# A change to a kernel

A Trainium2 kernel in Tile. Each change is traced through the code before it is run; then its result is given, and at the end why.

## The inputs

From the reference program:

~~~python
D_MODEL = 1024
BATCH = 1
SEQ = 1024
DEPTH = 1
PLE_DIM = 256
SB_HEADS = 8
SB_HEAD_DIM = 64
SB_WIDTH = SB_HEADS * SB_HEAD_DIM
SB_BLOCK = 128
ML_HEADS = 4
ML_HEAD_DIM = 128
ML_WIDTH = ML_HEADS * ML_HEAD_DIM
ML_CHUNK = 128
CONV_WIDTH = 4
PEER_HEADS = 8
PEER_KEYS = 128
PEER_EXPERTS = PEER_KEYS * PEER_KEYS
PEER_QDIM = 256
PEER_HALF = PEER_QDIM // 2
PEER_TOPK = 16
PEER_BLOCK = 128
ALPHA = (2.0 * DEPTH) ** 0.25
BETA = (8.0 * DEPTH) ** -0.25
LN_EPS = 1e-5
IN_SIZES = (SB_WIDTH, SB_WIDTH, SB_WIDTH, ML_WIDTH, ML_WIDTH, ML_WIDTH, ML_WIDTH, ML_HEADS, ML_HEADS, D_MODEL, D_MODEL)
IN_WIDTH = sum(IN_SIZES)
kernel_name = 'hybrid_stickbreak_mlstm_peer_deepnorm'
_first_inputs = setup_inputs
~~~

The reference program's inputs, by name, type and shape:

~~~text
x: float32 [1, 1024, 1024]
p: float32 [1, 1, 1024, 256]
ln0_g: float32 [1024]
ln0_b: float32 [1024]
w_in: float32 [1, 1024, 5640]
b_igate: float32 [1, 4]
b_fgate: float32 [1, 4]
conv_w: float32 [1, 4, 1024]
conv_b: float32 [1, 1024]
w_branch_sb: float32 [1, 512, 1024]
w_branch_ml: float32 [1, 512, 1024]
w_out: float32 [1, 1024, 1024]
ln1_g: float32 [1, 1024]
ln1_b: float32 [1, 1024]
peer_wq: float32 [1, 1024, 2048]
peer_k1: float32 [1, 128, 128]
peer_k2: float32 [1, 128, 128]
peer_u: float32 [1, 16384, 1024]
peer_v: float32 [1, 16384, 1024]
w_ple_gate: float32 [1, 1024, 1024]
w_ple: float32 [1, 256, 1024]
ln2_g: float32 [1, 1024]
ln2_b: float32 [1, 1024]
~~~

## The kernel

This version passes the check below. Parts that the changes do not touch are left out, as marked.

~~~python
import math
from contextlib import ExitStack
from itertools import chain
import concourse.bass as bass
import concourse.tile as tile
from concourse import mybir
from concourse._compat import with_exitstack
from concourse.masks import make_identity
F32 = mybir.dt.float32
F32R = mybir.dt.float32r
U32 = mybir.dt.uint32
U16 = mybir.dt.uint16
AF = mybir.ActivationFunctionType
OP = mybir.AluOpType
AX = mybir.AxisListType
D = 1024
S = 1024
P = 128
NTB = S // P
NH = 8
NM = 4
NE = 16384
ALPHA = 2.0 ** 0.25
LN_EPS = 1e-5
NEG = -(2.0 ** 100)
LOW = -3.0e38
ROW_US = 1.15
CD = 20
ED = 1
K = 6
ORDER = [(0, 1), (2, 3, 4)]
NC4 = 4
NR4 = 2
NC2 = 7
NCS = 7
RANKS = [(0, 0, 1, 16), (16, 1, 2, 8), (24, 2, 3, 5), (29, 3, 4, 4), (33, 4, 5, 3), (36, 5, 8, 2), (42, 8, 16, 1)]
NC50 = 50
STEP = 32768.0
def _classes():
    r, to = [], 0
    for lo in range(0, 16, 4):
        blocks = []
        for a0 in range(lo + 4):
            b0, b1 = lo // (a0 + 1), (lo + 4) // (a0 + 1)
            if b0 == b1:
                continue
            of, first, _, nb = [x for x in RANKS if x[1] <= a0 < x[2]][0]
            if blocks and blocks[-1][3] == a0 and blocks[-1][4:6] == (b0, b1) and blocks[-1][6] == (nb, first):
                blocks[-1] = blocks[-1][:3] + (a0 + 1,) + blocks[-1][4:]
            else:
                blocks.append((to, of + (a0 - first) * nb + b0, a0, a0 + 1, b0, b1, (nb, first)))
            to += b1 - b0
        r.append((blocks, to))
    return r
CLASSES = _classes()
BLOCKS = [(0, 1), (2, 3, 4), (5, 6, 7)]
DENSE = (3, 4, 7)
OFF = (0, 256, 0)
HOTS = "DAAD"
RATES = {"mix": 1.0, "branch": 1.0, "keys": 1.0, "choose": 1.0, "last": 1.0, "dense": 1.0}
FAST = {0}
FASTQ = {0}
SLOTS = 5
W = 384
TABLES = {AF.Exp: "natural_log_exp_and_others", AF.Ln: "natural_log_exp_and_others",
          AF.Sigmoid: "sigmoid_and_others", AF.Gelu: "gelu_and_others"}
class Merge:
    def __init__(self, *gens):
        self.live = [[0.0, i, g] for i, g in enumerate(gens)]
    def __iter__(self):
        now = 0.0
        while self.live:
            e = min(self.live, key=lambda x: x[:2])
            try:
                e[0] += next(e[2])
            except StopIteration:
                self.live.remove(e)
                continue
            t = min(x[0] for x in self.live)
            yield max(0.0, t - now)
            now = max(now, t)
class Stream:
    def __init__(self, load, split, ahead):
        self.items, self.load, self.split, self.ahead = [], load, split, ahead
        self.n, self.raw, self.out = 0, [], []
    def get(self, ap):
        assert self.items[self.n][0] is ap
        while len(self.out) < len(self.items) and len(self.out) <= self.n + 1:
            while len(self.raw) < len(self.items) and len(self.raw) <= self.n + self.ahead:
                self.raw.append(self.load(self.items[len(self.raw)][0]))
            i = len(self.out)
            self.out.append(self.split(self.raw[i]) if self.items[i][1] else [self.raw[i]])
        self.n += 1
        return self.out[self.n - 1]
@with_exitstack
def body(ctx: ExitStack, tc: tile.TileContext, a, out):
    nc = tc.nc
    sb = ctx.enter_context(tc.tile_pool(name="sb", bufs=1))
    ps = ctx.enter_context(tc.tile_pool(name="ps", bufs=1, space=bass.MemoryType.PSUM))
    dr = ctx.enter_context(tc.tile_pool(name="dr", bufs=1, space=bass.MemoryType.DRAM))
    vec, pe, pool, dma = nc.vector, nc.tensor, nc.gpsimd, nc.sync
    def order(after, before, kind=mybir.DependencyClass.NoSync):
        tc.add_manual_dep(after.ins, before.ins.name,
                          mybir.DependencyInfo(kind, mybir.DependencyReason.DATA), reason="order")
    class Chain:
        def __init__(self, depth):
            self.depth, self.past, self.gate = depth, [], None
        def __getattr__(self, op):
            def f(*args, **kw):
                x = getattr(vec, op)(*args, **kw)
                if self.gate:
                    order(x, self.gate, mybir.DependencyClass.Sync)
                self.past.append(x)
                if len(self.past) > self.depth:
                    order(x, self.past.pop(0), mybir.DependencyClass.Sync)
                return x
            return f
    class Act:
        table = load = None
        used = []
        def activation(self, o, i, f, **kw):
            want = TABLES.get(f)
            if want and want != self.table:
                self.load, self.table = nc.scalar.preload_act_table_set(want), want
                for x in self.used:
                    order(self.load, x)
                self.used = []
            x = nc.scalar.activation(o, i, f, **kw)
            if want:
                order(x, self.load)
                self.used.append(x)
        def loose(self, o, i, f):
            x = nc.scalar.activation(o, i, f)
            if self.table not in (None, TABLES[f]):
                order(nc.scalar.preload_act_table_set(self.table), x)
        def copy(self, o, i):
            nc.scalar.activation(o, i, AF.Copy)
    act = Act()
    def T(shape, dt, tag, bufs=1):
        return sb.tile(shape, dt, name=tag, tag=tag, bufs=bufs)
    def PT(tag, shape=(P, 512)):
        return ps.tile(list(shape), F32, name=tag, tag=tag, bufs={"g": 4, "z": 2, "m": 2}[tag])
    def c6(name, shape=(P, 4, W), dt=F32):
        return sb.tile(list(shape), dt, name=name, tag="c6", bufs=8)
    def c4(name, shape=(P, D)):
        return sb.tile(list(shape), F32, name=name, tag="c4", bufs=NC4)
    def r4(name):
        return sb.tile([P, D], F32, name=name, tag="r4", bufs=NR4)
    def c2(name, shape=(P, 512), dt=F32):
        return sb.tile(list(shape), dt, name=name, tag="c2", bufs=NC2)
    def csel(name, shape=(P, 512)):
        return sb.tile(list(shape), F32, name=name, tag="cs", bufs=NCS)
    first = [c4("xt") for _ in BLOCKS[0]]
    for j, xt in enumerate(first):
        dma.dma_start(xt, a["x"][j * P:(j + 1) * P, :])
    ident = T([P, P], F32, "ident")
    make_identity(nc, ident)
    identr = T([P, P], F32R, "identr")
    vec.tensor_copy(identr, ident)
    nident = T([P, P], F32, "nident")
    vec.tensor_scalar(nident, ident, -1.0, None, op0=OP.mult)
    qz = T([P, 2, 2, P], F32, "qz")
    vec.memset(qz, 0.0)
    alf = T([P, P], F32, "alf")
    vec.tensor_scalar(alf, ident, ALPHA, None, op0=OP.mult)
    zero = c2("zero")
    vec.memset(zero, 0.0)
    zrow = T([36, P], F32, "zrow")
    vec.memset(zrow, 0.0)
    ones4 = zrow[0:NM]
    vec.memset(ones4, 1.0)
    tmp = c2("tmp")
    pool.affine_select(tmp[:, :P], zero[:, :P], pattern=[[-1, P]], compare_op=OP.is_gt, fill=NEG, base=0,
                       channel_multiplier=1)
    maskz = T([P, P], F32R, "maskz")
    vec.tensor_copy(maskz, tmp[:, :P])
    tmp = c2("tmp")
    pool.affine_select(tmp[:, :P], zero[:, :P], pattern=[[1, P]], compare_op=OP.is_ge, fill=NEG, base=0,
                       channel_multiplier=-1)
# ... lines 180 to 182 left out
    for blocks, _ in CLASSES:
        for to, src, a0, a1, b0, b1, (nb, _) in blocks:
            pool.iota(posn[:, to:to + (a1 - a0) * (b1 - b0)], pattern=[[nb, a1 - a0], [1, b1 - b0]], base=src,
                      channel_multiplier=0, allow_small_or_imprecise_dtypes=True)
    vec.tensor_scalar(posn, posn, STEP, None, op0=OP.mult)
    iota128 = T([P, P], F32, "iota128")
    pool.iota(iota128, pattern=[[1, P]], base=0, channel_multiplier=0, allow_small_or_imprecise_dtypes=True)
    convw = T([P, 8, 4], F32, "convw")
    dma.dma_start(convw, a["convw"])
# ... lines 192 to 202 left out
    dma.dma_start(k12, a["k12"])
    def split(src, hi, lo):
        act.activation(hi, src, AF.Copy)
        vec.tensor_tensor(lo, src, hi, op=OP.subtract)
    def load_piece(ap):
        wf = T([P] + list(ap.shape[1:]), F32, "wf", 8)
        dma.dma_start(wf, ap)
        return wf
    def split_piece(wf):
        if wf.shape[1] == 2:
            hl = [T([P, 2, 512], F32R, "wf", 8) for _ in range(2)]
            split(wf, *hl)
            return hl
        halves = []
        for i in range(2):
            halves.append([c2("hl", (P, 4, P), F32R) for _ in range(2)])
            split(wf[:, 4 * i:4 * i + 4, :], *halves[i])
        return halves
    stream = Stream(load_piece, split_piece, 4)
    def mm(o, l, r, first, last):
        if len(l) == 1:
            pe.matmul(o, l[0], r[0], start=first, stop=last)
        else:
            pe.matmul(o, l[0], r[0], start=first, stop=False)
            pe.matmul(o, l[0], r[1], start=False, stop=False)
            pe.matmul(o, l[1], r[0], start=False, stop=last)
    class Plain:
        def __init__(self, *ts):
            self.ts = ts
        def put(self, q, c, src, gb):
            for k in range(4):
                act.activation(self.ts[q][:, k, c], src[:, k, :], AF.Identity, scale=gb[:, 0, 4 * q + k, None],
                               bias=gb[:, 1, 4 * q + k, None])
        def __call__(self, pc):
            return [self.ts[pc // 2][:, pc % 2 * 2:pc % 2 * 2 + 2, :]]
    class Halves:
        def __init__(self):
            self.hl = [[T([P, 4, 2 * P], F32R, "vr", K) for _ in range(2)] for _ in range(2)]
        def put(self, q, c, src, gb):
            split(src, self.hl[0][q][:, :, c], self.hl[1][q][:, :, c])
        def __call__(self, pc):
            i = pc % 2 * 2
            return [t[pc // 2][:, i:i + 2, :] for t in self.hl]
    def gemm(unit, other, blocks, evac, wide, width):
        npc = len(unit)
        acc = [PT("g") for _ in blocks]
        for pc in range(npc):
            w = stream.get(unit[pc])
            o = other(pc)
            for n, b in enumerate(blocks):
                c = slice(b * P, (b + 1) * P)
                for kk in range(2):
                    first, last = pc == 0 and kk == 0, pc == npc - 1 and kk == 1
                    if wide:
                        mm(acc[n], [t[:, kk, c] for t in o], [t[:, kk, :] for t in w], first, last)
                    else:
                        mm(acc[n][:, :width], [t[:, kk, c] for t in w], [t[:, kk, :] for t in o], first, last)
            us = len(blocks) * 8 * (width * 0.4167 + 3) * 1e-3
            if pc < npc - 1:
# ... lines 262 to 265 left out
    def load_ln(i):
        r = []
        for n in "gb":
            src = a[f"ln{i}_{n}"]
            t = T([P, D], F32, f"ln2{n}") if i == 2 else c4(f"ln{n}_")
            dma.dma_start(t, bass.AP(tensor=src.tensor, offset=src.offset, ap=[[0, P], [1, D]]))
            r.append(t)
        return r
    def standard(xt, st, read=None):
        s0, s1, q0, q1, m, v, y, c = (st[:, k:k + 1] for k in range(8))
        halves = [xt[:, k * 512:(k + 1) * 512] for k in range(2)]
        junk = c2("junk")
        if read:
            for h, s in zip(halves, (s0, s1)):
# ... lines 280 to 309 left out
        for _ in range(3):
# ... lines 311 to 319 left out
    def transpose_to(xt, xT, b, gb):
        for q in range(2):
            pt = PT("m")
            for k in range(4):
                pe.transpose(pt[:, k * P:(k + 1) * P], xt[:, (4 * q + k) * P:(4 * q + k + 1) * P], ident)
            xT.put(q, slice(b * P, (b + 1) * P), pt.rearrange("p (k t) -> p k t", k=4), gb)
    h1Ts = T([P, 8, SLOTS * P], F32, "h1T")
# ... lines 327 to 335 left out
    h0d = dr.tile([S, D], F32, name="h0d")
    h1d = dr.tile([S, D], F32, name="h1d")
    kTd = dr.tile([4, P, S], F32, name="kTd")
    vSd = dr.tile([4, P, NTB, P], F32, name="vSd")
    based = dr.tile([S, D], F32, name="based")
    ND = len(DENSE)
    Gd = dr.tile([ND, 8, 2, P, 64, 16], F32, name="Gd")
    def units(name):
        ap = a[name]
        return [[ap[u, pc] for pc in range(ap.shape[1])] for u in range(ap.shape[0])]
    plan = []
    def planned(name, order=None, fast=False):
        us = units(name)
        r = []
        for u in (range(len(us)) if order is None else order):
            stream.items += [(p, fast) for p in us[u]]
            r.append(us[u])
        return r
# ... lines 354 to 377 left out
    def pre(o):
        gb = load_ln(0) if o.i in FAST else None
        o.hT = Halves() if o.i in FAST else Plain(*[c6("hT")[:, :, :o.w] for _ in range(2)])
        xs = first if o.i == 0 else []
        for j in range(o.n):
            r = slice(o.t0 + j * P, o.t0 + (j + 1) * P)
            if o.i == 0:
                if j == 0:
                    for _ in layer_norm(xs, *gb):
                        pass
            else:
                xs.append(c4("xt"))
                dma.dma_start(xs[j], a["x"][r, :])
                standard(xs[j], T([P, 8], F32, "ns", 2), True)
                yield 4.0
            if o.i in FAST:
                dma.dma_start(h0d[r, :], xs[j])
            transpose_to(xs[j], o.hT, j, lnT[:, 0])
            yield 3.0
    def project(o):
        w, t0, hT = o.w, o.t0, o.hT
        rh = hT
        wiff = c2("wiff", (P, 8, 64))
        vec.memset(wiff[:, :, :36], 0.0)
        for c in range(2):
            dma.dma_start(wiff[:, :, 32 * c:32 * c + 4], a["wif"][:, :, 4 * c:4 * c + 4])
        wif = [wiff]
        if o.i in FAST:
            wif = [c2("wifs", (P, 8, 64), F32R) for _ in range(2)]
            split(wiff[:, :, :36], *[t[:, :, :36] for t in wif])
        pg = PT("m")
        for k in range(8):
            mm(pg[:36, :w], [t[:, k, :36] for t in wif], [t[:, k % 2, :] for t in hT(k // 2)], k == 0, k == 7)
        o.g = T([36, W], F32, "ifg", 1)[:, :w]
        F = slice(32, 32 + NM)
        fl = c2("fl")[:, :w]
        vec.tensor_scalar(o.g[0:NM], pg[0:NM, :w], bif[0:NM], None, op0=OP.add)
        vec.tensor_scalar(o.g[F], pg[F, :w], bif[F], None, op0=OP.add)
        act.activation(fl[F], o.g[F], AF.Abs)
        act.activation(fl[F], fl[F], AF.Exp, scale=-1.0)
        act.activation(fl[F], fl[F], AF.Ln, bias=1.0)
        vec.scalar_tensor_tensor(o.g[F], o.g[F], 0.0, fl[F], op0=OP.min, op1=OP.subtract)
        yield 24 * w * 0.42e-3
        o.qT = c6("qT")
        o.vx = T([P, 3, NM, 129], F32, "vx", 1)
        vec.memset(o.vx[:, :, :, 128:129], 1.0)
        def stored(dst, n):
            def f(m, p_):
                t = c2("stored")[:, :n]
                act.activation(t, p_[:, :n], AF.Copy)
                d = dst(m)
                dma.dma_start(d, t if len(d.shape) == 2 else t.rearrange("p (a b) -> p a b", a=4))
            return f
        tb, wm = o.tbs, o.q["main"]
        yield from gemm(wm[0], rh, range(4), stored(lambda m: kTd[m, :, t0:t0 + w], w), False, w)
        yield from gemm(wm[1], rh, range(o.n), stored(
            lambda n: vSd[:, :, tb[n], :].rearrange("a p d -> p a d"), 512), True, 512)
        yield from gemm(wm[2], rh, range(4), lambda m, p_: act.activation(o.qT[:, m, :w], p_[:, :w], AF.Copy),
                        False, w)
    def recurrent(o):
        w, rh, wm = o.w, o.hT, o.q["main"]
        def ev_conv(m, p_):
            raw = c2("raw")
            vec.tensor_copy(raw[:, 0:3], halo[:, m, :])
            act.activation(raw[:, 3:3 + w], p_[:, :w], AF.Copy)
            vec.tensor_copy(halo[:, m, :], raw[:, w:w + 3])
            y = o.cqk[m // 4][:, m % 4, :]
            act.activation(y, raw[:, 3:3 + w], AF.Identity, bias=convb[:, m:m + 1], scale=convw[:, m, 0:1])
            for j in range(1, 4):
                vec.scalar_tensor_tensor(y, raw[:, 3 - j:3 - j + w], convw[:, m, j:j + 1], y,
                                         op0=OP.mult, op1=OP.add)
        o.cqk = [c6("cqk")[:, :, :w] for _ in range(2)]
        yield from gemm(wm[3], rh, range(4), ev_conv, False, w)
        yield from gemm(wm[4], rh, range(4), lambda m, p_: ev_conv(m + 4, p_), False, w)
        o.mo = [csel("mo") for _ in range(o.n)]
        yield from gemm(wm[5], rh, range(o.n), lambda n, p_: act.activation(o.mo[n], p_, AF.Copy), True, 512)
        for m in range(8):
            sg = c2("csg")[:, :w]
            y = o.cqk[m // 4][:, m % 4, :]
            act.activation(sg, y, AF.Sigmoid)
            vec.scalar_tensor_tensor(y, y, 1.0 if m < 4 else 128.0 ** -0.5, sg, op0=OP.mult, op1=OP.mult)
        for n in range(o.n):
            act.activation(o.mo[n], o.mo[n], AF.Sigmoid)
        yield from gemm(wm[6], rh, range(o.n), lambda n, p_: act.activation(
            o.vx[:, n, :, 0:128], p_.rearrange("p (h d) -> p h d", h=NM), AF.Copy), True, 512)
    def attention(o):
        o.os = c6("osT")
        kl = o.t0 + o.w
        work = []
        for pr in range(4):
            for j in range(o.n):
                for e in range(2):
                    nb = o.tbs[j] + 1
                    cs = [(4, nb - 4), (0, 4)] if nb > 4 else [(0, nb)]
                    row = {"pr": pr, "j": j, "e": e, "nb": nb, "carry": 0.0, "done": [], "n": len(cs)}
                    work += [(row, lo, n, i == 0) for i, (lo, n) in enumerate(cs)]
        kv = {}
        def load(pr):
            kt = c4("kt")
            dma.dma_start(kt[:, :kl], kTd[pr, :, :kl])
            vt = c4("vt", (P, NTB, P))
            dma.dma_start(vt[:, :kl // P, :], vSd[pr, :, :kl // P, :])
            kv[pr] = kt, vt
        load(0)
        live = {}
        def s1(k):
            row, lo, n, first = work[k]
            pr, j, e, w = row["pr"], row["j"], row["e"], n * P
            if pr + 1 not in kv and pr < 3:
                load(pr + 1)
            rows = slice(e * 64, e * 64 + 64)
            q = row["q"] = qz[:, (pr * o.n + j) % 2, e, :]
            if first:
                act.activation(q[rows], o.qT[rows, pr, j * P:(j + 1) * P], AF.Copy, scale=0.125)
            pz = PT("z")
            pe.matmul(pz[:, :w], q, kv[pr][0][:, lo * P:lo * P + w], start=True, stop=True)
            if first:
                pe.matmul(pz[:, w - P:w], identr, maskz, start=False, stop=True, skip_group_check=True)
            sp = c2("asp")[:, :w]
            act.activation(sp, pz[:, :w], AF.Abs)
            act.activation(sp, sp, AF.Exp, scale=-1.0)
            act.activation(sp, sp, AF.Ln, bias=1.0)
            rt = c2("art")[:, :w]
            act.activation(rt, pz[:, :w], AF.Relu)
            live[k] = sp, rt
        def s2(k):
            row = work[k][0]
            sp, rt = live[k]
            vec.tensor_tensor_scan(sp[:, ::-1], sp[:, ::-1], rt[:, ::-1], row["carry"], OP.add, OP.add)
            row["carry"] = sp[:, 0:1]
        def s3(k):
            row, lo, n, first = work[k]
            sp = live.pop(k)[0]
            kt = kv[row["pr"]][0]
            pw = PT("m")
            for s in range(n):
                c = slice(s * P, (s + 1) * P)
                last = first and s == n - 1
                pe.matmul(pw[:, c], kt[:, (lo + s) * P:(lo + s + 1) * P], row["q"], start=True, stop=False)
                pe.matmul(pw[:, c], sp[:, c], nident, start=False, stop=not last)
                if last:
                    pe.matmul(pw[:, c], maskz, identr, start=False, stop=True)
            wT = c2("awT")
            act.activation(wT[:, :n * P], pw[:, :n * P], AF.Exp)
            row["done"].append((lo, n, wT))
        def s4(k):
            row = work[k][0]
            if len(row["done"]) < row["n"]:
                return
            rows = slice(row["e"] * 64, row["e"] * 64 + 64)
            po = PT("m")
            i = 0
            vt = kv[row["pr"]][1]
            for lo, n, wT in row["done"]:
                for s in range(n):
                    pe.matmul(po[:, :P], vt[:, lo + s, :], wT[:, s * P:(s + 1) * P],
                              start=i == 0, stop=i == row["nb"] - 1)
                    i += 1
            act.copy(o.os[rows, row["pr"], row["j"] * P:(row["j"] + 1) * P], po[rows, :P])
        N = len(work)
        for k in range(N + 3):
            if k < N:
                s1(k)
            if 0 <= k - 1 < N:
                s2(k - 1)
            if 0 <= k - 2 < N:
                s3(k - 2)
            if 0 <= k - 3 < N:
                s4(k - 3)
            yield 3.0 * (work[min(k, N - 1)][2] * P + 100) / 612
    def mlstm(o):
        li, lf, (mq, mk), vx = o.g[0:NM], o.g[32:32 + NM], o.cqk, o.vx
        for j in range(o.n):
            tsl = slice(j * P, (j + 1) * P)
            mo = o.mo[j]
            R = csel("mR", (P, 4, P))
            bcum, M, nM = (R[0:NM, i, :] for i in (1, 2, 3))
            R = R[0:68, 0, :]
            vec.memset(R, 0.0)
            G = R[0:NM, :]
            vec.tensor_tensor_scan(bcum, lf[:, tsl], zrow[32:32 + NM], 0.0, OP.add, OP.add)
            vec.tensor_tensor(G, li[:, tsl], bcum, op=OP.subtract)
            vec.tensor_tensor_scan(M, G, G, mprev, OP.max, OP.max)
            vec.tensor_scalar(nM, M, -1.0, None, op0=OP.mult)
            vec.tensor_scalar(R[32:32 + NM, :], nM, mprev, None, op0=OP.add)
            vec.tensor_tensor(R[64:64 + NM, :], nM, bcum, op=OP.subtract)
            dg = T([NM, NM], F32, "mdg", 1)
            vec.tensor_tensor(mprev, nM[:, P - 1:P], mprev, op=OP.add)
            vec.tensor_scalar(dg, ident[:NM, :NM], mprev, None, op0=OP.mult)
            vec.tensor_tensor(mprev, bcum[:, P - 1:P], M[:, P - 1:P], op=OP.add)
            pS = PT("m")
            for h in range(NM):
                pe.matmul(pS[:, h * P:(h + 1) * P], mk[:, h, tsl], mq[:, h, tsl], start=True, stop=True)
            sw = c2("msw", (P, NM, P))
            act.activation(sw, pS.rearrange("p (h t) -> p h t", h=NM), AF.Copy)
            yield 3.0
            pc = PT("m")
            pe.transpose(pc[:, :68], R, ident[:68, :68])
            pe.matmul(pc[:, 128:128 + NM], ones4, dg, start=True, stop=True)
            col = T([P, 68], F32, "mcolT", 1)
            vec.tensor_copy(col, pc[:, :68])
            ae = T([P, 3, NM], F32, "mae", 2)
            act.activation(ae[:, 2, :], pc[:, 128:128 + NM], AF.Exp)
            act.activation(ae[:, 0, :], col[:, 32:36], AF.Exp)
            vec.tensor_scalar(ae[:, 1, :], col[:, 64:68], 88.7, None, op0=OP.min)
            act.activation(ae[:, 1, :], ae[:, 1, :], AF.Exp)
            yield 2.0
            pE = PT("m")
            for h in range(NM):
                pe.matmul(pE[:, h * P:(h + 1) * P], identr, maskm, start=True, stop=False)
                pe.matmul(pE[:, h * P:(h + 1) * P], ident[:NM, h:h + 1].to_broadcast([NM, P]), nM,
                          start=False, stop=True)
            E = c2("mE", (P, NM, P))
            for h in range(NM):
                act.activation(E[:, h, :], pE[:, h * P:(h + 1) * P], AF.Exp, bias=col[:, h:h + 1])
            vec.tensor_tensor(sw, E, sw, op=OP.mult)
            yield 3.0
            pK = PT("m")
            for h in range(NM):
                pe.transpose(pK[:, h * P:(h + 1) * P], mk[:, h, tsl], ident)
            kn = c2("mkn", (P, NM, P))
            vec.tensor_tensor(kn, pK.rearrange("p (h e) -> p h e", h=NM),
                              E[:, :, P - 1:P].to_broadcast([P, NM, P]), op=OP.mult)
            yield 2.0
            nd = T([P, NM, 129], F32, "mnd", 1)
            for hp in range(2):
                p1 = PT("m", (P, 2, 129))
                for e in range(2):
                    h = 2 * hp + e
                    pe.matmul(p1[:, e, :], mq[:, h, tsl], Cst[h], start=True, stop=True)
                for e in range(2):
                    h = 2 * hp + e
                    act.activation(nd[:, h, :], p1[:, e, :], AF.Copy, scale=ae[:, 0, h:h + 1])
                yield 1.0
                p2 = PT("m", (P, 2, 129))
                for e in range(2):
                    h = 2 * hp + e
                    pe.matmul(p2[:, e, :], sw[:, h, :], vx[:, j, h, :], start=True, stop=True)
                vec.tensor_tensor(nd[:, 2 * hp:2 * hp + 2, :], nd[:, 2 * hp:2 * hp + 2, :], p2, op=OP.add)
                yield 1.0
                pC = PT("m", (P, 2, 129))
                for e in range(2):
                    h = 2 * hp + e
                    pe.matmul(pC[:, e, :], kn[:, h, :], vx[:, j, h, :], start=True, stop=True)
                for e in range(2):
                    h = 2 * hp + e
                    vec.scalar_tensor_tensor(Cst[h], Cst[h], ae[:, 2, h:h + 1], pC[:, e, :],
                                             op0=OP.mult, op1=OP.add)
                yield 1.0
            dn = T([P, NM], F32, "mdn", 2)
            act.activation(dn, nd[:, :, 128], AF.Abs)
            vec.tensor_tensor(dn, dn, ae[:, 1, :], op=OP.max)
            vec.reciprocal(dn, dn)
            om = csel("mom", (P, NM, P))
            for h in range(NM):
                vec.scalar_tensor_tensor(om[:, h, :], nd[:, h, 0:128], dn[:, h:h + 1],
                                         mo[:, h * P:(h + 1) * P], op0=OP.mult, op1=OP.mult)
            yield 3.0
            po = PT("m")
            for h in range(NM):
                pe.transpose(po[:, h * P:(h + 1) * P], om[:, h, :], ident)
            act.activation(mq[:, :, tsl], po.rearrange("p (k t) -> p k t", k=4), AF.Copy)
            yield 2.0
    def back(acc, hT, n, u, by, alone=False):
        for k in range(4):
            pe.matmul(acc[:, k * P:(k + 1) * P], hT(2 * u + k // 2)[0][:, k % 2, n * P:(n + 1) * P], by,
                      start=alone, stop=alone, skip_group_check=not alone)
    def gates(o):
        o.yT = [c6("yT")[:, :, :o.w] for _ in range(2)]
        for u in range(2):
            yield from gemm(o.q["gate"][u], o.hT, range(4), lambda m, p_: act.copy(o.yT[u][:, m, :], p_[:, :o.w]),
                            False, o.w)
    def branch(o):
        w = o.w
        yT = o.yT
        for u in range(2):
            act.activation(yT[u], yT[u], AF.Sigmoid)
        for br, src in enumerate((o.os, o.cqk[0])):
            for u in range(2):
                gt = [None] * 4
                def gate(m, p_):
                    gt[m] = c2("gt_")[:, :w]
                    act.activation(gt[m], p_[:, :w], AF.Sigmoid)
                def mix(m, p_):
                    yt = yT[u][:, m, :]
                    if br == 0:
                        vec.tensor_tensor(yt, p_[:, :w], yt, op=OP.mult)
                    else:
                        vec.tensor_tensor(gt[m], p_[:, :w], gt[m], op=OP.mult)
                        vec.tensor_tensor(yt, yt, gt[m], op=OP.add)
                if br == 1:
                    yield from gemm(o.q["gate"][2 + u], o.hT, range(4), gate, False, w)
                yield from gemm(o.q["mix"][2 * br + u], Plain(src[:, :, :w]), range(4), mix, False, w)
        mx = [c4("mx") for _ in range(o.n)]
        if o.i in FAST:
# ... lines 673 to 678 left out
        for n in range(o.n):
            st = T([P, 8], F32, "ns", 2)
            for u in range(2):
                acc = PT("g")
                for k in range(8):
                    pe.matmul(acc, yT[k // 4][:, k % 4, n * P:(n + 1) * P], wo[u][k // 2][:, k % 2, :],
                              start=k == 0, stop=k == 7)
                    if k == 0 and o.i not in FAST:
                        back(acc, o.hT, n, u, alf)
                c = slice(u * 512, (u + 1) * 512)
# ... lines 689 to 700 left out
    def best(v, s, VI, head, half):
        V, I = (t[:, half, head, :] for t in VI)
        v.max(V[:, 0:8], s)
        v.max_index(I[:, 0:8], V[:, 0:8], s)
        v.match_replace(s, V[:, 0:8], s, LOW)
        v.max(V[:, 8:16], s)
        v.max_index(I[:, 8:16], V[:, 8:16], s)
    def keys(o):
        w = o.w
        r1 = o.h1
        o.hold = [c6("hold", (P, 8, P)) for _ in range(2)] if o.i == 0 and o.n == 2 else None
        o.VI = [(T([P, 2, NH, 16], F32, "V", 3), T([P, 2, NH, 16], U16, "I", 3)) for _ in range(o.n)]
        def ev_q(u):
            def f(m, p_):
                hh = u * 4 + m
                head, half = hh // 2, hh % 2
                q = c2("pq")[:, :w]
                act.activation(q, p_[:, :w], AF.Copy)
                psc = PT("m")
                for j in range(o.n):
                    pe.matmul(psc[:, j * P:(j + 1) * P], q[:, j * P:(j + 1) * P], k12[:, half, :],
                              start=True, stop=True)
                sc = c2("sc", (P, 4, P))
                n = 1 if o.hold else o.n
                act.activation(sc[:, :n], psc[:, :n * P].rearrange("p (j n) -> p j n", j=n), AF.Copy)
                for j in range(n):
                    best(vec, sc[:, j, :], o.VI[j], head, half)
                if o.hold:
                    act.copy(o.hold[hh // 8][:, hh % 8, :], psc[:, P:2 * P])
            return f
        for u in range(4):
            yield from gemm(o.q["q"][u], r1, range(4), ev_q(u), False, w)
    def embed(o):
        r1 = o.h1
        pTf = c4("pTf", (P, 2, 512))[:, :, :o.w]
        dma.dma_start(pTf, a["pT"][:, :, o.t0:o.t0 + o.w])
        for u in range(2):
            c = slice(u * 512, (u + 1) * 512)
            gs = [c2("gs") for _ in range(o.n)]
            yield from gemm(o.q["ple"][u][0], r1, range(o.n),
                            lambda n, p_: act.activation(gs[n], p_, AF.Sigmoid), True, 512)
            def ev_p(n, p_):
                r = slice(o.t0 + n * P, o.t0 + (n + 1) * P)
                vec.tensor_tensor(gs[n], gs[n], p_, op=OP.mult)
                if o.i in FASTQ:
                    h = c2("h1p")
                    dma.dma_start(h, h1d[r, c])
                    vec.scalar_tensor_tensor(gs[n], h, ALPHA, gs[n], op0=OP.mult, op1=OP.add)
                else:
                    h = PT("m")
                    back(h, r1, n, u, ident, True)
                    vec.scalar_tensor_tensor(gs[n], h, ALPHA, gs[n], op0=OP.mult, op1=OP.add)
                    if o.tbs[n] not in DENSE:
                        h1 = c2("h1p")
                        act.copy(h1, h)
                        dma.dma_start(h1d[r, c], h1)
                dma.dma_start(based[r, c], gs[n])
                if u == 1:
                    ex.add(o.tbs[n])
            yield from gemm(o.q["ple"][u][1], lambda pc: [pTf], range(o.n), ev_p, True, 512)
    chosen = {}
    cvec, evec = Chain(CD), Chain(ED)
    def choose(o, tbs):
        for tb in tbs:
            j = tb - o.tbs[0]
            V, I = o.VI[j]
            if o.hold and j == 1:
                for hh in range(2 * NH):
                    best(cvec, o.hold[hh // 8][:, hh % 8, :], o.VI[j], hh // 2, hh % 2)
# ... lines 770 to 813 left out
            for i, (_, n) in enumerate(CLASSES):
                k = slice(4 * i, 4 * i + 4)
                step = NH if n * 4 * NH <= D else NH // 2
                for h in range(0, NH, step):
# ... lines 818 to 820 left out
                    cvec.tensor_tensor(eq, ci[:, h, None, :n].to_broadcast(shape),
                                       fp[:, h, k, None].to_broadcast(shape), op=OP.subtract)
                    cvec.tensor_reduce(idf[:, h, k], eq, axis=AX.X, op=OP.min, apply_absolute_value=True)
                    yield 2 * (step * 4 * n + 60) * 1.05e-3
            vidx = T([P, P], U32, "vidx", 5)
# ... lines 826 to 835 left out
            else:
                chosen[tb] = vidx, gt
                cvec.gate = x if o.hold and j == 0 else None
                ex.add(tb)
                yield 1.0
    def spread(tb, vidx, gt):
# ... lines 842 to 848 left out
        by = HOTS
        pt = PT("z", (P, 4, P))
        pe.transpose(pt[:, 0], f[:, 0], ident)
        pe.transpose(pt[:, 1], f[:, 1], ident)
        pe.transpose(pt[:, 2], gt.rearrange("p h k -> p (h k)"), ident)
        act.copy(sel[:, 0:3], pt[:, 0:3])
        if "A" in by:
            act.activation(sel[:, 3], pt[:, 2], AF.Copy, scale=-1.0)
        yield 2.0
        for q in range(8):
            st = [c4("stage", (P, 64, 16)) for _ in range(2)]
            for t in range(q * 16, q * 16 + 16, 4):
                A, B = (csel(n, (P, 4, P)) for n in ("ohA", "ohB"))
# ... lines 862 to 871 left out
                for k in range(4):
                    pe.matmul(pg[:, k], B[:, k], A[:, k], start=True, stop=True)
                for i in range(2):
                    act.copy(st[i][:, :, t % 16:t % 16 + 4],
                             pg[:, :, i * 64:(i + 1) * 64].rearrange("p k i -> p i k"))
                yield 2.0
            for i in range(2):
                dma.dma_start(Gd[d, q, i], st[i])
    def slot(tb):
        o = [o for o in blks if tb in o.tbs][0]
        j = tb - o.tbs[0]
        return o.h1T[:, :, j * P:(j + 1) * P]
    def halve():
        r = [[c6("h1s", dt=F32R) for _ in range(2)] for _ in range(2)]
        for q in range(2):
            for d, tb in enumerate(DENSE):
                c = slice(d * P, (d + 1) * P)
                split(slot(tb)[:, 4 * q:4 * q + 4, :], *[t[:, :, c] for t in r[q]])
        return r
    def dense(h1s):
# ... lines 892 to 895 left out
        def back(e, y, wv):
            for d in range(ND):
                for c in range(2):
                    pe.matmul(acc[d][c], y[:, d * P:(d + 1) * P], wv[:, c * 512:(c + 1) * 512],
                              start=e == 0, stop=e == P - 1)
        def load(e):
            if e < P:
                i, k = divmod(e, 64)
                src = Gd[:, :, i, :, k:k + 8, :].rearrange("d q p i t -> p (d q) i t")
                for c in range(2):
                    dma.dma_start(gp[e // 8 % 2][c], src[:, 4 * ND * c:4 * ND * (c + 1)])
        load(0)
        for e in range(P):
# ... lines 909 to 922 left out
            if len(todo) > 1:
                back(*todo.pop(0))
            yield 9.2
        back(*todo.pop(0))
        g, b = ln2
        hs = []
# ... lines 929 to 938 left out
    class Experts:
        def __init__(self):
            self.todo, self.ready, self.gens = [], [], []
            self.e = self.v = None
            self.fifo = []
            self.rate = 1.0
            self.half = []
        def add(self, tb):
            self.half.append(tb)
            if self.half.count(tb) == 2:
                self.todo.append(tb)
        def row(self, idx, s, use):
            vr = T([P, D], F32, "vr", K)
            pool.indirect_dma_start(out=vr, out_offset=None, in_=use[0],
                                    in_offset=bass.IndirectOffsetOnAxis(ap=idx[:, s:s + 1], axis=0))
            self.fifo.append((vr, use[1]))
            while len(self.fifo) >= K:
                self.pop()
        def pop(self):
            vr, f = self.fifo.pop(0)
            f(vr)
        def flush(self):
            while self.fifo:
                self.pop()
        def first(self, tb):
            vidx, gt = chosen[tb]
            w = T([P, P], F32, "w", 2)
            h = r4("h1r")
            dma.dma_start(h, h1d[tb * P:(tb + 1) * P, :])
            for s in range(P):
                self.row(vidx, s, (a["u"], lambda vr, s=s: evec.scalar_tensor_tensor(
                    vr, vr, 1.0, h, op0=OP.mult, op1=OP.mult, accum_out=w[:, s:s + 1])))
                yield ROW_US
            self.flush()
            self.ready.append((tb, w, vidx, gt))
        def second(self, tb, w, vidx, gt):
            act.loose(w, w, AF.Gelu)
            vec.tensor_tensor(w, w, gt.rearrange("p h k -> p (h k)"), op=OP.mult)
            acc = r4("acc")
            dma.dma_start(acc, based[tb * P:(tb + 1) * P, :])
            for s in range(P):
                self.row(vidx, s, (a["v"], lambda vr, s=s: evec.scalar_tensor_tensor(
                    acc, vr, w[:, s:s + 1], acc, op0=OP.mult, op1=OP.add)))
                yield ROW_US
            self.flush()
            g, b = ln2
            for _ in layer_norm([acc], g, b):
                dma.dma_start(out[tb * P:(tb + 1) * P, :], acc)
            yield 1.0
        def step(self):
            if self.e is None and self.todo and len(self.ready) < 1:
                self.e = self.first(self.todo.pop(0))
            if self.v is None and self.ready:
                self.v = self.second(*self.ready.pop(0))
            t = None
            for k in "ev":
                g = getattr(self, k)
                if g is not None:
                    try:
                        t = (t or 0.0) + next(g)
                    except StopIteration:
                        setattr(self, k, None)
                        t = t or 0.0
            return t
    ex = Experts()
    ln2 = []
    def main():
        yield from pre(blks[0])
        ln2.extend(load_ln(2))
        for i, o in enumerate(blks):
            if i == 0:
                yield from project(o)
            ex.rate = RATES["mix"]
            yield from Merge(attention(o), chain(recurrent(o), Merge(mlstm(o), gates(o))))
            ex.rate = RATES["branch"]
            yield from branch(o)
            ex.rate = RATES["keys"]
            if i + 1 < len(blks):
                nxt = blks[i + 1]
                yield from Merge(keys(o), pre(nxt))
                ex.rate = RATES["choose"]
                yield from Merge(choose(o, ORDER[i]), chain(embed(o), project(nxt)))
            else:
                h1s = halve()
                yield from keys(o)
                ex.rate = RATES["last"]
                yield from Merge(choose(o, [t for t in o.tbs if t in DENSE]), embed(o))
                ex.rate = RATES["dense"]
                yield from Merge(choose(o, [t for t in o.tbs if t not in DENSE]), dense(h1s))
    now = bg = 0.0
    for c in main():
        now += c * ex.rate
        while bg < now:
            t = ex.step()
            if t is None:
                bg = now
                break
            bg += t
    while ex.step() is not None:
        pass
def _pieces(w):
    k, n = w.shape
    return w.reshape(k // 256, 2, P, n // 512, 512).transpose(3, 0, 2, 1, 4)
def layout(i):
    w_in = i["w_in"][0]
    r = {
        "x": i["x"][0],
        "pT": i["p"][0, 0].T.reshape(2, P, S).transpose(1, 0, 2),
        "wmain": _pieces(w_in[:, :3584]),
        "wif": w_in[:, 3584:3592].reshape(8, P, 8).transpose(1, 0, 2),
        "wgate": _pieces(w_in[:, 3592:]),
        "b_i": i["b_igate"][0][:, None],
        "b_f": i["b_fgate"][0][:, None],
        "convw": i["conv_w"][0].T.reshape(8, P, 4).transpose(1, 0, 2),
        "convb": i["conv_b"][0].reshape(8, P).T,
        "wbsb": _pieces(i["w_branch_sb"][0]),
        "wbml": _pieces(i["w_branch_ml"][0]),
        "wout": _pieces(i["w_out"][0]),
        "wq": _pieces(i["peer_wq"][0]),
        "k12": _np_stack([i["peer_k1"][0].T, i["peer_k2"][0].T]),
        "uE": i["peer_u"][0].reshape(P, P, 8, P).transpose(0, 3, 2, 1),
        "u": i["peer_u"][0],
        "v": i["peer_v"][0],
        "wpg": _pieces(i["w_ple_gate"][0]),
        "wple": _pieces(i["w_ple"][0]),
    }
    r["lnT"] = _np_stack([_np_stack([_row(i[f"ln{n}_{c}"]).reshape(8, P).T for c in "gb"]) for n in range(2)])
    for n in range(3):
        for c in "gb":
            r[f"ln{n}_{c}"] = _row(i[f"ln{n}_{c}"])
    return r
def _row(v):
    return v if v.ndim == 1 else v[0]
def _np_stack(parts):
    import numpy as np
    return np.stack(parts, axis=1)
def kernel(**inputs):
    import numpy as np
    import concourse.bacc as bacc
    from concourse.bass_utils import run_bass_kernel_spmd
    nc = bacc.Bacc("TRN2", target_bir_lowering=False, num_devices=1, dynamic_dma_scratch_size=4096)
    arrays, aps = {}, {}
    for name, v in layout({k: np.asarray(v) for k, v in inputs.items()}).items():
        v = np.ascontiguousarray(v)
        arrays[f"in_{name}_dram"] = v
        aps[name] = nc.dram_tensor(f"in_{name}_dram", v.shape, mybir.dt.from_np(v.dtype), kind="ExternalInput").ap()
    out = nc.dram_tensor("out_0_dram", (S, D), F32, kind="ExternalOutput").ap()
    with tile.TileContext(nc, schedule_with_timeline_sim=True) as tc:
        body(tc, aps, out)
    r = run_bass_kernel_spmd(nc, [arrays], core_ids=[0])
    return r.results[0]["out_0_dram"].reshape(1, S, D)
~~~

## The check

Each version is built for the chip and then run in the instruction-level simulator with its race detector on. The run must end, and the outputs must be finite and agree with the reference within bounds. A version can fail by a data race, a semaphore race, a deadlock, NaN or inf, wrong values, a read of memory that it has not written, or a refusal by the build. The simulator fills memory that was never written with NaN and refuses most reads of bytes that still belong to an earlier tile. Tile gives a tile its slot at its first write; tiles of one tag take their slots in the order in which the code first writes them, while other ready work may be reordered; a deadlock over slots is found when the kernel is built.

## Change 1, to the kernel above

~~~diff
--- before.py
+++ after.py
@@ -493,30 +493,28 @@
             pe.matmul(pz[:, :w], q, kv[pr][0][:, lo * P:lo * P + w], start=True, stop=True)
             if first:
                 pe.matmul(pz[:, w - P:w], identr, maskz, start=False, stop=True, skip_group_check=True)
+            zs = c2("azs")[:, :w]
+            act.copy(zs, pz[:, :w])
             sp = c2("asp")[:, :w]
             act.activation(sp, pz[:, :w], AF.Abs)
             act.activation(sp, sp, AF.Exp, scale=-1.0)
             act.activation(sp, sp, AF.Ln, bias=1.0)
             rt = c2("art")[:, :w]
             act.activation(rt, pz[:, :w], AF.Relu)
-            live[k] = sp, rt
+            live[k] = sp, rt, zs
         def s2(k):
             row = work[k][0]
-            sp, rt = live[k]
+            sp, rt, _ = live[k]
             vec.tensor_tensor_scan(sp[:, ::-1], sp[:, ::-1], rt[:, ::-1], row["carry"], OP.add, OP.add)
             row["carry"] = sp[:, 0:1]
         def s3(k):
             row, lo, n, first = work[k]
-            sp = live.pop(k)[0]
-            kt = kv[row["pr"]][0]
+            sp, _, zs = live.pop(k)
             pw = PT("m")
             for s in range(n):
                 c = slice(s * P, (s + 1) * P)
-                last = first and s == n - 1
-                pe.matmul(pw[:, c], kt[:, (lo + s) * P:(lo + s + 1) * P], row["q"], start=True, stop=False)
-                pe.matmul(pw[:, c], sp[:, c], nident, start=False, stop=not last)
-                if last:
-                    pe.matmul(pw[:, c], maskz, identr, start=False, stop=True)
+                pe.matmul(pw[:, c], zs[:, c], ident, start=True, stop=False)
+                pe.matmul(pw[:, c], sp[:, c], nident, start=False, stop=True)
             wT = c2("awT")
             act.activation(wT[:, :n * P], pw[:, :n * P], AF.Exp)
             row["done"].append((lo, n, wT))
~~~

### Trace

1. Hunks in order.
   - `s1`: new tile `zs = c2("azs")[:, :w]`, tag `c2` (NC2 = 7 slots of 512 fp32), written by a ScalarE copy of `pz` (PSUM tag `z`).
   - `live[k]` becomes a triple, and `s2` unpacks it.
   - `s3`: `kt`, `row["q"]` and the second use of `maskz` go. The first matmul takes `zs[:, c]` against `ident`, the second always stops the group. PSUM tag `m` (2 slots) is used as before.
   - No pool size, semaphore or DRAM tensor changes.

2. Is the algebra kept? A matmul computes `lhsT.T @ rhs`, as the Trainium skill's TensorE page says. `zs[:, c]` has queries on partitions and keys on columns, so `zs.T @ ident` is [key, query], the layout that `kt.T @ q` gave. For the diagonal block `pz` already holds the mask, added by `identr, maskz` with `start=False`, so the copy carries -2^100 there. Dropping the `maskz, identr` matmul therefore avoids counting it twice. In the identity product 0 * -2^100 is a finite zero, so nothing becomes NaN. With one chunk of n = 1 and with n = 4 the slices cover exactly `w`. Values are kept.

3. Are the new operands legal and written? ScalarE reads PSUM and writes fp32 SBUF, which is allowed. `act.copy` fills all of `[:, :w]`, and `s3` reads `c` for s < n, so only up to n * P = w. `ident` is fp32 like `zs`. The accumulation has `start=True` then `start=False` over the same columns, with no other group opened between them. The copy needs no activation table through `Act`, so no load moves. No fault here.

4. Does losing the `row["q"]` read in `s3` open a reuse of `qz`? The remaining reader is the `pz` matmul in `s1`. The next overwrite of that half is another tracked access to the same tile, which Tile orders after that matmul. `kv` tiles still have their readers in `s1` and `s4`. Closed.

5. Do seven `c2` slots still suffice? Code order of first writes for iteration k is `azs_k, asp_k, art_k`, then `s3(k-2)` with `pw_{k-2}` (tag `m`) and `awT_{k-2}` (tag `c2`), then `s4(k-3)` with `po` (tag `m`).
   - First trip: zs0, sp0, rt0; second: zs1, sp1, rt1; that is 6 tiles. Third trip: zs2 takes slot 7, and sp2 waits. The scan `s2(0)` frees rt0, and the `pw_0` matmuls free zs0 and sp0 before `awT_0` is needed, since they need only an `m` slot. So attention alone does not lock, provided PE work may run ahead.

6. How does a row of two chunks change that? `cs = [(4, nb - 4), (0, 4)] if nb > 4`. Block 0 has nb 1 and 2, so one chunk. Block 1 has nb 3, 4, 5, so one row kind of three has two. Block 2 has nb 6, 7, 8, so every row has two, with 4 * 3 * 2 * 2 = 48 items. For a first chunk k, `s4(k)` returns at `len(row["done"]) < row["n"]`, so `awT_k` stays until `po_{k+1}`, which needs `awT_{k+1}`. That tile is first written in iteration k+3, after `azs, asp, art` of k+3.

7. What else holds `c2` at that time? `Merge(attention(o), chain(recurrent(o), Merge(mlstm(o), gates(o))))` interleaves `mlstm`. It writes `msw`, yields, yields, writes `mE`, does `yield 3.0`, then makes `pK` (tag `m`) and `mkn` (tag `c2`). `mE` is read by the `mkn` product, and `msw` is read by the later `p2` matmuls. Both stay held at that yield, because `p2` comes behind `pK`, `mkn` and `p1` in code order.

8. Take iteration k+3 of block 2 falling in that yield, with k a first chunk, followed by `pK` in the code.
   - `m` order is `pw_{k+1}`, `pK`, `pw_{k+2}`. `pw_{k+1}` is released by the Exp that writes `awT_{k+1}`; `pK` is released by the write of `mkn`. Both are `c2` tiles later than `art_{k+3}`.
   - So the two `m` slots are taken, and `pw_{k+2}` cannot start.
   - Held `c2` tiles: `azs_{k+3}`, `asp_{k+3}`, `azs_{k+2}`, `asp_{k+2}`, `awT_k`, `msw`, `mE`. That is 7 of 7.
   - Next in order is `art_{k+3}`, which finds no slot. It is followed by `awT_{k+1}` and `mkn`, each waiting behind it.
   The cycle is complete: `art` waits for a release, releases wait for `pw_{k+2}` or `mkn`, and those wait for tiles after `art`.

9. Does the same count fit without the change? Held would be `asp_{k+3}`, `asp_{k+2}`, `awT_k`, `msw`, `mE`: 5, and `art` makes 6, with one slot spare. The new tile lives from `s1` to `s3`, so two copies are held at this point, which turns 6 into 8.

10. Does the meeting in step 8 occur? Attention items in block 2 yield 3.0 * (n * P + 100) / 612, between 1.75 and 3.0, summing to about 129. The printed `recurrent` gemm calls take on the order of 80 in the same units (part of `gemm` is left out), and `mlstm` has about 21 per j with three j. So `mlstm` overlaps the rest of attention. The `yield 3.0` after `mE` holds about one attention iteration, and half of those have k as a first chunk. With three such windows in block 2 and possibly one in block 1, at least one hit is likely but depends on exact times.

11. Other windows: between `msw` and `mE` only `msw` is held, giving 5 + 1 + 1 = 7, which fits. After `mkn`, `p1`, `p2` and `pC` evacuate into `mnd` and `Cst`, not `c2`, so they drain. In block 0 no `awT_k` is stuck, giving 4 + 2 + 1 = 7, which also fits. The risk lies in the two-chunk rows.

12. Weighing: values, legality and first writes close in steps 2 to 4. The one fault found is slot exhaustion in tag `c2`, which the build's slot allocation would meet before any run. It is not certain, because the alignment in step 10 rests on yield sums with some lines unseen. The forecast is a deadlock when the kernel is built.

Verdict before the run: it deadlocks (chance of passing: 24 in 100).

### Result

The version deadlocked.

~~~text
DeadlockException: Deadlock detected!
Tile z_13050 (needed by I-13051, InstMatmult from kernel.py::493) is waiting for a slot of tag 'z' (without tag= or offset=, a tile's tag is its name) of pool 'ps' (bufs=2); all of that tag's slots are held by z_12944, z_12999.
Tile art_12952 (needed by I-12953, InstActivation from kernel.py::128) is waiting for a slot of tag 'c2' of pool 'sb' (bufs=7); all of that tag's slots are held by asp_12886, asp_12948, awT_12902, azs_12884, azs_12946, mkn_12918, msw_12701.
Tile m_12976 (needed by I-12977, InstMatmult from kernel.py::613) is waiting for a slot of tag 'm' (without tag= or offset=, a tile's tag is its name) of pool 'ps' (bufs=2); all of that tag's slots are held by m_12955, m_12966.
Tile h1s_14923 (needed by I-14927, InstActivation from kernel.py::128) is waiting for a slot of tag 'c6' of pool 'sb' (bufs=8); all of that tag's slots are held by cqk_11130, cqk_11131, hT_7491, hT_7492, osT_11109, qT_9334, yT_12703, yT_12704.
Tile g_13994 (needed by I-14000, InstMatmult from kernel.py::224) is waiting for a slot of tag 'g' (without tag= or offset=, a tile's tag is its name) of pool 'ps' (bufs=4); all of that tag's slots are held by g_13921, g_13922, g_13923, g_13924.
Tile wf_14106 (needed by I-14107, InstDMACopy from kernel.py::209) is waiting for a slot of tag 'wf' (without tag= or offset=, a tile's tag is its name) of pool 'sb' (bufs=8); all of that tag's slots are held by wf_13332, wf_13441, wf_13525, wf_13925, wf_13960, wf_13998, wf_14033, wf_14076.
If the tiles on a line above must be live at the same time, raise bufs= for their tag or give some of them another tag.
  line 1084, in kernel: with tile.TileContext(nc, schedule_with_timeline_sim=True) as tc:
~~~

## Trying a fix

Step 8 found it: `art_12952` waits for `c2` (bufs=7) while `azs_12884`, `azs_12946` take two slots; `mkn_12918` stands where that step put `mE`. Scores need storage outside `c2`; tag `cs` has room for them without new SBUF.

~~~diff
--- before.py
+++ after.py
@@ -494,5 +494,5 @@
             if first:
                 pe.matmul(pz[:, w - P:w], identr, maskz, start=False, stop=True, skip_group_check=True)
-            zs = c2("azs")[:, :w]
+            zs = csel("azs")[:, :w]
             act.copy(zs, pz[:, :w])
             sp = c2("asp")[:, :w]
~~~

Tag `c2` gets back its former sequence of first writes. In code order tag `cs` holds at most three `azs`, three `mo` and one `mR`: exactly its seven slots. `mom` comes after the last use of its `mR`, and `mo[j]` ends there. SBUF does not grow. The remaining risk is changed timing: the kernel already relied on work running ahead over tags `c2` and `m`. Left-out lines likely keep no `cs` tile through attention, so a pass is favoured. Chance of passing: 83 in 100.

The patched version passed the check.

The pass confirms that the build no longer deadlocks and that moving `azs` to tag `cs` is enough. It does not prove the code-order count of seven, which rests partly on left-out lines; the patched version was not run on a chip. The patch cures the fault and keeps the whole change. It gives up the spare `cs` slots. By the same code-order count a tag of three slots for `azs` alone should also do, if SBUF has room; that was not tried.

## Why change 1 failed

Tiles of one tag are first written in the order of the code, as the check states, so a tile without a slot also stops the later tiles of its tag, even those whose writing would let PSUM slots go. Before the change `c2` held two `asp`, `awT`, `msw` and `mkn` at this point; `art` made six of seven, and work could run ahead to the releases.

On a chip. The build stops while the instructions are being ordered, so no program exists and nothing reaches a chip.

The trace in hindsight. The forecast was right, and steps 5, 6 and 8 decided it: two `azs`, two `asp` and a stuck `awT` in `c2`, with `art` as the tile that finds no slot, and both `m` slots taken.

Step 6 is false where it says that `s4(k)` returns for a first chunk. In iteration k+3 `s3(k+1)` runs before `s4(k)`, so `row["done"]` already holds both chunks and `s4(k)` opens a `po`; `s4(k+1)` computes the same product again. `awT_k` still stays as step 6 concludes, because both products also need `awT_{k+1}`, which stands behind `art_{k+3}`.

Step 8 is false in its window: "`msw`, `mE`" are held there; the message shows `msw_12701` and `mkn_12918`, so the stall came after `mkn` was written. Its `m` order is false too: the `po` of `s4(k)` follows `pw_{k+1}`, and these two, not `pw_{k+1}` and `pK`, fill tag `m`. The numbers fit: between `m_12966` and `m_12976` there is room for exactly the eight matmuls and the copy of a `po` with nb = 8.

Step 11 is false: "After `mkn`, `p1`, `p2` and `pC` evacuate into `mnd` and `Cst`, not `c2`, so they drain." Those need `m` slots, which are held, and `msw` and `mkn` stay until `p2` and `pC`: 4 + 1 + 2 = 7.

Step 10 rested partly on left-out `gemm` lines; the result does not show the meeting that it weighed, since the stall came in the later window.

To carry over. When a change adds a tile of a shared tag that lives across pipeline stages, count that tag's holders at every point of each interleaved generator, including those waiting only for a PSUM slot, against `bufs`. A count above `bufs` is a deadlock where every release waits, directly or through another tag, for the tile without a slot or for one behind it; otherwise the tile only waits.
